# Tail of the feed-forward stage: deferred vector work as stepped generators, earlier reloads of the residual rows, and output for the first two row tiles built from a bias prefill plus an accumulating DMA

A Trainium2 kernel in Tile, reviewed for correctness before it was run.

## The reference

~~~python
import math
import jax, jax.numpy as jnp
from jax import lax
import numpy as np
D_MODEL = 1024
BATCH = 1
SEQ = 256
DEPTH = 1
DEC_BATCH = 1
DEC_SEQ = 256
PAST_LEN = 128
RET_HEADS = 4
RET_QK_DIM = 128
RET_V_DIM = 256
RET_QK_W = RET_HEADS * RET_QK_DIM
RET_V_W = RET_HEADS * RET_V_DIM
RET_CHUNK = 128
MLA_HEADS = 8
MLA_NOPE = 128
MLA_ROPE = 64
MLA_V = 128
Q_LORA = 256
KV_LORA = 128
MLA_QK = MLA_NOPE + MLA_ROPE
MLA_V_W = MLA_HEADS * MLA_V
Q_BLOCK = 128
IN_SPLITS = (RET_QK_W, RET_QK_W, RET_V_W, RET_V_W, Q_LORA, KV_LORA, MLA_ROPE, D_MODEL, D_MODEL)
IN_WIDTH = sum(IN_SPLITS)
D_FF = 2816
CONV_W = 3
ROPE_THETA = 10000.0
LN_EPS = 1e-5
RMS_EPS = 1e-6
DEEPNORM_ALPHA = (2.0 * DEPTH) ** 0.25
DEEPNORM_BETA = (8.0 * DEPTH) ** -0.25
kernel_name = "hybrid_retention_mla_convffn_encoder"
def _layernorm(x):
    xf = x.astype(jnp.float32)
    mu = jnp.mean(xf, axis=-1, keepdims=True)
    xc = xf - mu
    var = jnp.mean(xc * xc, axis=-1, keepdims=True)
    return (xc * lax.rsqrt(var + LN_EPS)).astype(x.dtype)
def _rmsnorm(x, g):
    xf = x.astype(jnp.float32)
    y = xf * lax.rsqrt(jnp.mean(xf * xf, axis=-1, keepdims=True) + RMS_EPS)
    return y.astype(x.dtype) * g
def _rope_tables(seq, dim):
    inv = 1.0 / (ROPE_THETA ** (jnp.arange(0, dim, 2, dtype=jnp.float32) / dim))
    ang = jnp.arange(seq, dtype=jnp.float32)[:, None] * inv[None, :]
    return jnp.cos(ang), jnp.sin(ang)
def _apply_rope(x, cos, sin):
    extra = x.ndim - 3
    c = cos.reshape(cos.shape[0], *([1] * extra), cos.shape[-1])
    s = sin.reshape(sin.shape[0], *([1] * extra), sin.shape[-1])
    xf = x.astype(jnp.float32)
    x1, x2 = jnp.split(xf, 2, axis=-1)
    return jnp.concatenate([x1 * c - x2 * s, x2 * c + x1 * s], axis=-1).astype(x.dtype)
def _retention_one_direction(q, k, v, log_gamma, strict):
    B, S, H, DK = q.shape
    DV = v.shape[-1]
    C = RET_CHUNK
    N = S // C
    qc = q.reshape(B, N, C, H, DK)
    kc = k.reshape(B, N, C, H, DK)
    vc = v.reshape(B, N, C, H, DV)
    idx = jnp.arange(C, dtype=jnp.float32)
    diff = idx[:, None] - idx[None, :]
    keep = (diff > 0) if strict else (diff >= 0)
    decay = jnp.where(keep[None], jnp.exp(log_gamma[:, None, None] * jnp.maximum(diff, 0.0)[None]), 0.0)
    scores = jnp.einsum('bnqhd,bnkhd->bnhqk', qc, kc) * decay[None, None]
    intra = jnp.einsum('bnhqk,bnkhe->bnqhe', scores, vc)
    q_decay = jnp.exp(log_gamma[None, :] * (idx[:, None] + 1.0))
    k_decay = jnp.exp(log_gamma[None, :] * (C - 1.0 - idx)[:, None])
    chunk_decay = jnp.exp(log_gamma * C)
    kv_chunk = jnp.einsum('bnchd,bnche->nbhde', kc * k_decay[None, None, :, :, None], vc)
    def step(state, kv_n):
        return chunk_decay[None, :, None, None] * state + kv_n, state
    _, states = lax.scan(step, jnp.zeros((B, H, DK, DV), jnp.float32), kv_chunk)
    cross = jnp.einsum('bnchd,nbhde->bnche', qc * q_decay[None, None, :, :, None], states)
    return (intra + cross).reshape(B, S, H, DV)
def _bidirectional_retention(q, k, v, decay_fwd, decay_bwd):
    dt = v.dtype
    qf, kf, vf = q.astype(jnp.float32), k.astype(jnp.float32), v.astype(jnp.float32)
    lg_f = jnp.log(jax.nn.sigmoid(decay_fwd.astype(jnp.float32)))
    lg_b = jnp.log(jax.nn.sigmoid(decay_bwd.astype(jnp.float32)))
    o_f = _retention_one_direction(qf, kf, vf, lg_f, False)
    o_b = jnp.flip(_retention_one_direction(jnp.flip(qf, 1), jnp.flip(kf, 1), jnp.flip(vf, 1), lg_b, True), 1)
    return (o_f + o_b).astype(dt)
def _mla_attention(q_nope, q_rope, k_nope, k_rope, v):
    B, S, H, _ = q_nope.shape
    NB = S // Q_BLOCK
    scale = MLA_QK ** -0.5
    def blockify(t):
        return jnp.moveaxis(t.reshape(B, NB, Q_BLOCK, *t.shape[2:]), 1, 0)
    def one_block(args):
        qn, qr = args
        s = jnp.einsum('bqhd,bkhd->bhqk', qn, k_nope) + jnp.einsum('bqhr,bkr->bhqk', qr, k_rope)
        p = jax.nn.softmax(s.astype(jnp.float32) * scale, axis=-1).astype(v.dtype)
        return jnp.einsum('bhqk,bkhe->bqhe', p, v)
    out = lax.map(one_block, (blockify(q_nope), blockify(q_rope)))
    return jnp.moveaxis(out, 0, 1).reshape(B, S, H * MLA_V)
def _dwconv3(a, w, b):
    ap = jnp.pad(a, ((0, 0), (1, 1), (0, 0)))
    return ap[:, :-2] * w[0] + ap[:, 1:-1] * w[1] + ap[:, 2:] * w[2] + b
def _encoder_layer(x, c, w_ada, b_ada, w_in, ret_decay_fwd, ret_decay_bwd, ret_gn_g, w_ret_o,
                   q_norm_g, kv_norm_g, w_uq, w_uk, w_uv, w_mla_o, w_out, ln1_g, ln1_b,
                   w_up, conv_w, conv_b, w_down, ln2_g, ln2_b):
    B, S, D = x.shape
    ada = jax.nn.silu(c) @ w_ada + b_ada
    sh1, sc1, g1, sh2, sc2, g2 = jnp.split(ada[:, None, :], 6, axis=-1)
    cos_r, sin_r = _rope_tables(S, RET_QK_DIM)
    cos_m, sin_m = _rope_tables(S, MLA_ROPE)
    h = _layernorm(x) * (1.0 + sc1) + sh1
    proj = h @ w_in
    offs, acc = [], 0
    for w in IN_SPLITS[:-1]:
        acc += w
        offs.append(acc)
    rq, rk, rv, rg, dq, dkv, kr, gA, gB = jnp.split(proj, offs, axis=-1)
    rq = _apply_rope(rq.reshape(B, S, RET_HEADS, RET_QK_DIM), cos_r, sin_r)
    rk = _apply_rope(rk.reshape(B, S, RET_HEADS, RET_QK_DIM), cos_r, sin_r) * (RET_QK_DIM ** -0.5)
    rv = rv.reshape(B, S, RET_HEADS, RET_V_DIM)
    ro = _bidirectional_retention(rq, rk, rv, ret_decay_fwd, ret_decay_bwd)
    ro = _layernorm(ro).reshape(B, S, RET_V_W) * ret_gn_g
    y_a = (jax.nn.silu(rg) * ro) @ w_ret_o
    cq = _rmsnorm(dq, q_norm_g)
    qm = (cq @ w_uq).reshape(B, S, MLA_HEADS, MLA_QK)
    q_nope, q_rope = qm[..., :MLA_NOPE], _apply_rope(qm[..., MLA_NOPE:], cos_m, sin_m)
    ckv = _rmsnorm(dkv, kv_norm_g)
    k_nope = (ckv @ w_uk).reshape(B, S, MLA_HEADS, MLA_NOPE)
    v_m = (ckv @ w_uv).reshape(B, S, MLA_HEADS, MLA_V)
    k_rope = _apply_rope(kr, cos_m, sin_m)
    y_b = _mla_attention(q_nope, q_rope, k_nope, k_rope, v_m) @ w_mla_o
    merged = jax.nn.sigmoid(gA) * y_a + jax.nn.sigmoid(gB) * y_b
    f = merged @ w_out
    x = _layernorm(DEEPNORM_ALPHA * x + (1.0 + g1) * f) * ln1_g + ln1_b
    h = _layernorm(x) * (1.0 + sc2) + sh2
    a, bgate = jnp.split(h @ w_up, 2, axis=-1)
    a = _dwconv3(a, conv_w, conv_b)
    y = (jax.nn.gelu(a, approximate=False) * bgate) @ w_down
    x = _layernorm(DEEPNORM_ALPHA * x + (1.0 + g2) * y) * ln2_g + ln2_b
    return x
def setup_inputs(seed: int = 0) -> dict:
    key = jax.random.key(seed)
    ks = jax.random.split(key, 32)
    nrm = lambda k, shp, s: jax.random.normal(k, shp, jnp.float32) * s
    L, D = DEPTH, D_MODEL
    base_decay = jnp.log(2.0 ** (5.0 + jnp.arange(RET_HEADS, dtype=jnp.float32)) - 1.0)
    return {
        "x_prompt": nrm(ks[0], (BATCH, SEQ, D), 1.0),
        "x_sample": nrm(ks[1], (DEC_BATCH, DEC_SEQ, D), 1.0),
        "c_prompt": nrm(ks[2], (BATCH, D), 1.0),
        "c_sample": nrm(ks[3], (DEC_BATCH, D), 1.0),
        "w_ada": nrm(ks[4], (L, D, 6 * D), 0.1 * D ** -0.5),
        "b_ada": nrm(ks[5], (L, 6 * D), 0.01),
        "w_in": nrm(ks[6], (L, D, IN_WIDTH), D ** -0.5),
        "ret_decay_fwd": base_decay[None] + nrm(ks[7], (L, RET_HEADS), 0.01),
        "ret_decay_bwd": base_decay[None] + nrm(ks[8], (L, RET_HEADS), 0.01),
        "ret_gn_g": 1.0 + nrm(ks[9], (L, RET_V_W), 0.01),
        "w_ret_o": nrm(ks[10], (L, RET_V_W, D), RET_V_W ** -0.5),
        "q_norm_g": 1.0 + nrm(ks[11], (L, Q_LORA), 0.01),
        "kv_norm_g": 1.0 + nrm(ks[12], (L, KV_LORA), 0.01),
        "w_uq": nrm(ks[13], (L, Q_LORA, MLA_HEADS * MLA_QK), Q_LORA ** -0.5),
        "w_uk": nrm(ks[14], (L, KV_LORA, MLA_HEADS * MLA_NOPE), KV_LORA ** -0.5),
        "w_uv": nrm(ks[15], (L, KV_LORA, MLA_V_W), KV_LORA ** -0.5),
        "w_mla_o": nrm(ks[16], (L, MLA_V_W, D), MLA_V_W ** -0.5),
        "w_out": nrm(ks[17], (L, D, D), DEEPNORM_BETA * D ** -0.5),
        "ln1_g": 1.0 + nrm(ks[18], (L, D), 0.01),
        "ln1_b": nrm(ks[19], (L, D), 0.01),
        "w_up": nrm(ks[20], (L, D, 2 * D_FF), D ** -0.5),
        "conv_w": nrm(ks[21], (L, CONV_W, D_FF), CONV_W ** -0.5),
        "conv_b": nrm(ks[22], (L, D_FF), 0.01),
        "w_down": nrm(ks[23], (L, D_FF, D), DEEPNORM_BETA * D_FF ** -0.5),
        "ln2_g": 1.0 + nrm(ks[24], (L, D), 0.01),
        "ln2_b": nrm(ks[25], (L, D), 0.01),
    }
def reference(x_prompt, x_sample, c_prompt, c_sample, w_ada, b_ada, w_in, ret_decay_fwd, ret_decay_bwd,
              ret_gn_g, w_ret_o, q_norm_g, kv_norm_g, w_uq, w_uk, w_uv, w_mla_o, w_out, ln1_g, ln1_b,
              w_up, conv_w, conv_b, w_down, ln2_g, ln2_b):
    params = (w_ada, b_ada, w_in, ret_decay_fwd, ret_decay_bwd, ret_gn_g, w_ret_o, q_norm_g, kv_norm_g,
              w_uq, w_uk, w_uv, w_mla_o, w_out, ln1_g, ln1_b, w_up, conv_w, conv_b, w_down, ln2_g, ln2_b)
    y_prompt, y_sample = x_prompt, x_sample
    for l in range(DEPTH):
        layer_params = [p[l] for p in params]
        y_prompt = _encoder_layer(y_prompt, c_prompt, *layer_params)
        y_sample = _encoder_layer(y_sample, c_sample, *layer_params)
    return (y_prompt, y_sample)
_first_inputs = setup_inputs
def setup_inputs(seed=0):
    import zlib
    import numpy as np
    out = dict(_first_inputs(seed))
    spreads = {}
    factors = {'b_ada': 5.94,
     'ret_gn_g': 200.0,
     'q_norm_g': 33.517,
     'kv_norm_g': 36.656,
     'ln1_g': 183.349,
     'ln1_b': 180.105,
     'conv_b': 200.0,
     'ln2_g': 186.977,
     'ln2_b': 183.159,
     'w_up': 4.435,
     'conv_w': 5.713,
     'w_down': 4.445}
    for name, (base, spread) in spreads.items():
        noise = np.random.default_rng([zlib.crc32(name.encode()), seed]).standard_normal(out[name].shape)
        drawn = base * np.exp(spread * noise) if base else spread * noise
        out[name] = __import__('jax').numpy.asarray(drawn.astype(out[name].dtype))
    for name, factor in factors.items():
        out[name] = (out[name] * factor).astype(out[name].dtype)
    return out
_narrow_inputs = setup_inputs
def setup_inputs(seed=0):
    out = dict(_narrow_inputs(seed))
    wider = {'ret_gn_g': 5.52, 'ln1_g': 5.34, 'ln1_b': 5.21, 'ln2_g': 6.44, 'ln2_b': 6.44}
    for name, times in wider.items():
        mean = out[name].mean()
        out[name] = (mean + times * (out[name] - mean)).astype(out[name].dtype)
    return out
_drawn_inputs = setup_inputs
def setup_inputs(seed=0):
    import zlib
    import numpy as np
    out = dict(_drawn_inputs(seed))
    spreads = {}
    factors = {}
    for name, (base, spread) in spreads.items():
        noise = np.random.default_rng([zlib.crc32(name.encode()), seed]).standard_normal(out[name].shape)
        drawn = base * np.exp(spread * noise) if base else spread * noise
        out[name] = __import__('jax').numpy.asarray(drawn.astype(out[name].dtype))
    for name, factor in factors.items():
        out[name] = (out[name] * factor).astype(out[name].dtype)
    return out
~~~

## The kernel before

This version passed the check below.

Parts that the change does not touch are left out, as marked.

~~~python
import math
from contextlib import ExitStack
import numpy as np
import concourse.bass as bass
import concourse.tile as tile
from concourse import mybir
from concourse._compat import with_exitstack
F32 = mybir.dt.float32
F32R = mybir.dt.float32r
AF = mybir.ActivationFunctionType
ALU = mybir.AluOpType
AX = mybir.AxisListType
PSUM = bass.MemoryType.PSUM
DRAM = bass.MemoryType.DRAM
PE = mybir.EngineType.PE
FILL_MLA, FILL_RET = 0.46, 7.0
EARLY_GA = 1
NP = 11
WARM_FIRST, WARM_THEN, WARM_FLIP = 9, 16, {1: 5, 3: 2}
IN_ORDER = {PE, mybir.EngineType.Activation, mybir.EngineType.DVE}
D = 1024
S = 256
T = 512
NK = D // 128
HR = 4
HM = 8
DFF = 2816
NF = DFF // 128
OFF_RQ, OFF_RK, OFF_RV, OFF_RG, OFF_DQ, OFF_GA, OFF_GB = 0, 512, 1024, 2048, 3072, 3520, 4544
LATENT = 448
ALPHA = 2.0 ** 0.25
LN_EPS = 1e-5
RMS_EPS = 1e-6
SCALE_M = 192.0 ** -0.5
_CONSTS = {}
# ... lines 36 to 64 left out
_CTAB, _CWHERE = _const_table()
N_CONST = _CTAB.shape[1]
def drain(gen):
    for _ in gen:
        pass
def interleave(main, filler, ratio):
# ... lines 71 to 79 left out
    drain(filler)
def chain(*gens):
    for g in gens:
        yield from g
@with_exitstack
def encoder_kernel(ctx: ExitStack, tc: tile.TileContext, ins, outs):
    nc = tc.nc
    T_BUFS = 72
    cpool = ctx.enter_context(tc.tile_pool(name="cpool", bufs=1))
    tpool = ctx.enter_context(tc.tile_pool(name="tpool", bufs=T_BUFS))
    wpool = ctx.enter_context(tc.tile_pool(name="wpool", bufs=1))
    spool = ctx.enter_context(tc.tile_pool(name="spool", bufs=4))
    pspool = ctx.enter_context(tc.tile_pool(name="pspool", bufs=8, space=PSUM))
    dpool = ctx.enter_context(tc.tile_pool(name="dpool", bufs=1, space=DRAM))
    def t512(dt, name):
        return tpool.tile([128, 512], dt, tag="t", name=name)
    def ps512(name):
        return pspool.tile([128, 512], F32, tag="ps", name=name)
    def small(cols, name):
        return spool.tile([128, cols], F32, tag=f"s{cols}", name=name, bufs=8)
# ... lines 100 to 104 left out
    last_split = []
    def sub(out, a, b, eng=None):
        return (eng or dve).tensor_tensor(out=out, in0=a, in1=b, op=ALU.subtract)
    def mul(out, a, b, eng=None):
        (eng or dve).tensor_tensor(out=out, in0=a, in1=b, op=ALU.mult)
    def add(out, a, b, eng=None):
        (eng or dve).tensor_tensor(out=out, in0=a, in1=b, op=ALU.add)
    def split_into(hi, lo, src, eng=None):
# ... lines 113 to 125 left out
    cst = cpool.tile([128, 128], F32, name="cst")
    tabs = [t512(F32, f"tab{i}") for i in range(4)]
    C = {k: tabs[(a - 128) // 512][:, (a - 128) % 512:(a - 128) % 512 + b - a] if a else cst for k, (a, b) in _CWHERE.items()}
    c16 = cpool.tile([16, 128], F32, name="c16")
# ... lines 130 to 133 left out
    b_rows = cpool.tile([6 * NK, 128], F32, name="b_rows")
# ... lines 135 to 141 left out
    def w_raw(pieces, cols, name):
        raw = wpool.tile([128, 2048], F32, tag="raw", name=name + "_r", bufs=2)
# ... lines 144 to 146 left out
    def w_tiles(name):
        return (wpool.tile([128, 2048], F32R, tag="whi", name=name + "_h", bufs=2),
                wpool.tile([128, 2048], F32R, tag="wlo", name=name + "_l", bufs=2))
# ... lines 150 to 196 left out
    vec_rows = cpool.tile([n_vec, 128], F32, name="vec_rows")
    dbase = cpool.tile([128, 1], F32, name="dbase")
# ... lines 199 to 208 left out
    ones_f = cpool.tile([128, 128], F32, name="ones_f")
    dve.memset(ones_f, 1.0)
    ones = cpool.tile([128, 128], F32R, name="ones")
    dve.tensor_copy(ones, ones_f)
    c16s = cpool.tile([16, 128], F32, name="c16s")
    act.activation(c16s, c16, AF.Silu)
    csil = cpool.tile([128, 2, NK], F32, name="csil")
    c32 = cpool.tile([128, NK, 32], F32, name="c32")
    dve.memset(c32, 0.0)
    bT = cpool.tile([128, 6, NK], F32, name="bT")
# ... lines 219 to 232 left out
    half_m = cpool.tile([128, 4], F32, name="half_m")
# ... lines 234 to 239 left out
    def ln_mv(parts, name):
        st = spool.tile([128, 12], F32, tag="st", name=name + "_st", bufs=6)
# ... lines 242 to 266 left out
    vecs = cpool.tile([128, n_vec], F32, name="vecs")
# ... lines 268 to 275 left out
    sh1 = cpool.tile([128, NK, 2], F32, name="sh1")
    sc1 = cpool.tile([128, NK, 2], F32, name="sc1")
# ... lines 278 to 300 left out
    def modulated(ps_of, sc, sh, k, groups, dst, name, on_act, between=None):
        for g in groups:
            src = ps_of(g)
            cols = slice(g * 256, (g + 1) * 256)
            f = spool.tile([128, 256], F32, tag="mod", name=f"{name}{k}_{g}", bufs=4)
# ... lines 306 to 344 left out
    dscr = dpool.tile([128, 16], F32, name="dscr")
    def decay_start():
        euler = cpool.tile([128, 1], F32, name="euler")
# ... lines 348 to 351 left out
        dtab = cpool.tile([128, 16], F32, name="dtab")
# ... lines 353 to 356 left out
    def decay_tile(h):
        d = t512(F32, f"decay{h}")
        for kt in range(2):
            src = bass.AP(dscr.tensor, dscr.offset + h * 512 + kt * 128, [[1, 128], [1, 256]])
            nc.gpsimd.dma_start(d[:, kt * 256:(kt + 1) * 256], src)
        return d
    sh2 = cpool.tile([128, NK, 2], F32, name="sh2")
    sc2 = cpool.tile([128, NK, 2], F32, name="sc2")
    gates = {}
    def ada_chunk(which, cc):
        col = which * D + cc * 512
        acc = [t512(F32, f"acc{which}_{cc}_{g}") for g in range(2)]
        for kq in range(4):
            for k in range(2):
                raw = t512(F32, f"araw{which}_{cc}_{kq}_{k}")
                nc.sync.dma_start(raw, w_ada[:, kq * 2 + k, col:col + 512])
                for g in range(2):
                    s = csil[:, g, kq * 2 + k:kq * 2 + k + 1]
                    if kq == 0 and k == 0:
                        dve.tensor_scalar(out=acc[g], in0=raw, scalar1=s, scalar2=None, op0=ALU.mult)
                    else:
                        dve.scalar_tensor_tensor(out=acc[g], in0=raw, scalar=s, in1=acc[g],
                                                 op0=ALU.mult, op1=ALU.add)
            yield 0.0
        parts = [split(acc[g], f"accp{which}_{cc}_{g}") for g in range(2)]
        if which in (2, 5):
            bb = t512(F32, f"bb{which}_{cc}")
            nc.gpsimd.dma_start(bb, ins["b_ada"][:, col:col + 512].to_broadcast([128, 512]))
        yield 0.0
        yield 0.0
        for g in range(2):
            ps = ps512(f"ps_sum{which}_{cc}_{g}")
            pe.matmul(ps, ones, parts[g][0], start=True, stop=False)
            pe.matmul(ps, ones, parts[g][1], start=False, stop=True)
            full = t512(F32, f"ada{which}_{cc}_{g}")
            if which in (2, 5):
                dve.scalar_tensor_tensor(out=full, in0=ps, scalar=1.0, in1=bb, op0=ALU.add, op1=ALU.add)
                if which == 5:
                    act.mul(full, full, 1.0 / ALPHA)
                gates[which, g, cc] = full
            else:
                blocks = full.rearrange("p (k f) -> p k f", k=4)
                mul(blocks, ps.rearrange("p (k f) -> p k f", k=4), ident.unsqueeze(1).to_broadcast([128, 4, 128]))
                v = small(4, f"adv{which}_{cc}_{g}")
                dve.reduce_sum(out=v, in_=blocks, axis=AX.X)
                dst, one = (sh2, 0.0) if which == 3 else (sc2, 1.0)
                ks = slice(cc * 4, cc * 4 + 4)
                dve.scalar_tensor_tensor(out=dst[:, ks, g], in0=v, scalar=one, in1=bT[:, which, ks], op0=ALU.add, op1=ALU.add)
        yield 0.86
    with tc.manual_schedule(engines={PE}):
# ... lines 407 to 424 left out
        def gate_b():
            for j in range(1, 4):
                wc = gb_w1[0] if j == 1 else k_cols(w_in, 0, NK, OFF_GB + j * 256, 256, f"wgb{j}")
                for i in range(2):
                    f = 2 * j + i
# ... lines 430 to 437 left out
        def gate_a(js):
            for j in js:
                wc = k_cols(w_in, 0, NK, OFF_GA + j * 256, 256, f"wga{j}")
                for i in range(2):
# ... lines 442 to 448 left out
                    if j < EARLY_GA:
                        act.copy(gA[f], ps)
                    else:
                        act.activation(gA[f], ps, AF.Sigmoid)
        fill_b = chain(gate_b(), gate_a(range(EARLY_GA)))
        def take(gen, cost):
            got = 0.0
            while got < cost:
                try:
                    got += next(gen)
                except StopIteration:
                    return
        with tc.manual_schedule(engines=IN_ORDER - {PE}):
# ... lines 462 to 470 left out
            ada_done(0)
            h_tile(0, lambda: lat_lo(0))
            lat_hi(1)
            h_tile(1, lambda: lat_lo(1))
            flip_x(4)
            flip_x(5)
# ... lines 477 to 486 left out
            for q in range(1, 4):
# ... lines 488 to 499 left out
                if q == 1:
                    gb_part(0, (1,))
                    flip_x(6)
                    flip_x(7)
                else:
                    gb_part(2 * q - 2)
                if q == 2:
# ... lines 507 to 516 left out
        for t in range(4):
            p = ps_lat[t]
            sq = spool.tile([128, 256], F32, tag="mod", name=f"sq{t}", bufs=4)
            ms = small(2, f"ms{t}")
            act.activation(sq, p[:, 0:256], AF.Square, scale=1.0 / 16.0, accum_out=ms[:, 0:1])
            sq = spool.tile([128, 256], F32, tag="mod", name=f"sqk{t}", bufs=4)
            act.activation(sq[:, :128], p[:, 256:384], AF.Square, scale=128.0 ** -0.5, accum_out=ms[:, 1:2])
            rs = rstd_of(ms, RMS_EPS, 2, f"rms{t}")
            lt = t512(F32, f"lat{t}")
            kr = p[:, 384:448]
            ct, st = C["cost"][:, (t % 2) * 64:(t % 2) * 64 + 64], C["sint"][:, (t % 2) * 64:(t % 2) * 64 + 64]
            t1, t2 = small(64, f"kr1_{t}"), small(64, f"kr2_{t}")
            mul(t1, kr, ct)
            mul(t2[:, 0:32], kr[:, 32:64], st[:, 0:32])
            mul(t2[:, 32:64], kr[:, 0:32], st[:, 32:64])
            add(lt[:, 384:448], t1, t2)
            dve.tensor_scalar(out=lt[:, 0:256], in0=p[:, 0:256], scalar1=rs[:, 0:1], scalar2=None, op0=ALU.mult)
            dve.tensor_scalar(out=lt[:, 256:384], in0=p[:, 256:384], scalar1=rs[:, 1:2], scalar2=None, op0=ALU.mult)
            lat.append(lt)
        take(fill_b, 8.0)
# ... lines 537 to 547 left out
        KL = [t512(F32R, f"KL{i}") for i in range(2)]
# ... lines 549 to 554 left out
        act.copy(K2[64:128], ps[0:64])
        sub(KL[0][0:64], ps[0:64], as32(K2[0:64]))
        act.copy(KL[1][64:128], as32(KL[0][0:64]))
        take(fill_b, 2.6)
# ... lines 559 to 563 left out
        def rope(ps, cos, sin, block, name):
            a, b = t512(F32, name + "_a"), t512(F32, name + "_b")
            n = block // 2
            for p0 in range(0, 128, block):
                for i, o in ((p0, p0 + n), (p0 + n, p0)):
                    act.copy(b[o:o + n], ps[i:i + n])
            mul(halves(a), halves(ps), cos.unsqueeze(1).to_broadcast([128, 2, 256]))
            mul(halves(b), halves(b), sin.unsqueeze(1).to_broadcast([128, 2, 256]))
            add(a, a, b)
            return a
        def mla_proj(j):
# ... lines 575 to 586 left out
            for i in range(2):
# ... lines 588 to 595 left out
                if i == 0:
# ... lines 597 to 600 left out
                    act.copy(qa[0:64], qr[0:64])
                    sub(qa[64:128], qr[0:64], as32(qa[0:64]))
                    act.copy(qb[64:128], qr[64:128])
                    sub(qb[0:64], qr[64:128], as32(qb[64:128]))
                    yield 1.3
            v = []
# ... lines 607 to 660 left out
        DF, DW = 2, 4
        def mla():
            units = [(h, g) for h in range(HM) for g in range(2)]
            projs = {j: mla_proj(j) for j in range(4)}
            yield from projs[0]
            for n in range(len(units) + DW):
                if n < len(units):
                    scores(*units[n])
                    yield 1.1
                if n % 4 == 0 and n // 4 + 1 < 4:
                    nxt = projs[n // 4 + 1]
                if n // 4 + 1 < 4:
                    for _ in range(2):
                        c = next(nxt, None)
                        if c is not None:
                            yield c
                if 0 <= n - DF < len(units):
                    flip(*units[n - DF])
                    yield 0.44
                if n // 4 + 1 < 4:
                    c = next(nxt, None) if n % 4 < 3 else None
                    if c is not None:
                        yield c
                    if n % 4 == 3:
                        for c in nxt:
                            yield c
                if 0 <= n - DW:
                    weigh(*units[n - DW])
                    yield 0.65
                if n % 2 and n > 2:
                    next(sums, None)
        later = chain(*[ada_chunk(w, c) for w in (4, 3, 2) for c in range(2)])
        w_down = ins["w_down"][0].rearrange("(k p) f -> p k f", p=128)
        wsum = {(j, i): dpool.tile([128, 528], F32, name=f"wsum{j}_{i}")[:, :512] for j in range(1, 5) for i in range(NP)}
        def presums():
            def block(r, c, i):
                return w_down[:, 2 * i + r, c * 512:(c + 1) * 512]
            def move(dst, src, **kw):
                tc.keep_in_program_order(nc.gpsimd.dma_start(dst, src, **kw))
            def first(i):
                for j, (r, c) in ((1, (0, 1)), (2, (1, 1)), (3, (1, 1)), (4, (1, 0))):
                    move(wsum[j, i], block(r, c, i))
            def second(i):
                move(wsum[1, i], block(0, 0, i), accum_op=ALU.add)
                move(wsum[3, i], block(0, 1, i), accum_op=ALU.add)
            def third(i):
                move(wsum[2, i], wsum[1, i], accum_op=ALU.add)
            def fourth(i):
                move(wsum[4, i], wsum[2, i], accum_op=ALU.add)
            for n in range(NP + 3):
                for d, f in ((3, fourth), (2, third), (1, second), (0, first)):
                    if 0 <= n - d < NP:
                        f(n - d)
                yield
# ... lines 715 to 718 left out
        def out_b():
            for gate in gB + gA[:2 * EARLY_GA]:
                tc.keep_in_program_order(act.activation(gate, gate, AF.Sigmoid))
            for j in range(4):
                wc = k_cols(w_mla_o, 0, NK, j * 256, 256, f"wmo{j}")
                for i in range(2):
                    f = 2 * j + i
                    ps = ps512(f"ps_yb{f}")
                    feat(wc, NK, i * 128, attn, ps)
                    mul(gB[f], gB[f], ps)
                    yB[f] = gB[f]
                    yield 5.2
        ret = {}
        def ret_proj(h):
# ... lines 733 to 738 left out
            qk = []
            for i, (cs, sn) in enumerate((("cosq", "sinq"), ("cosk", "sink"))):
                ps = ps512(f"ps_rqk{h}_{i}")
                feat(wc, NK, i * 128, hT, ps)
# ... lines 743 to 767 left out
        def ret_scores(h, g):
# ... lines 769 to 774 left out
            f = t512(F32, f"sd{h}_{g}")
            mul(halves(f), halves(ps), halves(dec)[:, :, ::-1])
            sd[h, g] = split(f, f"sds{h}_{g}")
        def ret_out(h, g):
# ... lines 779 to 787 left out
            for qt in range(2):
                st = spool.tile([128, 12], F32, tag="st", name=f"lnr{h}_{g}_{qt}_st", bufs=6)
# ... lines 790 to 792 left out
        def ret_norm(h):
            mv = ret_mv.pop(h)
            rs = rstd_of(mv[:, :, :, 1], LN_EPS, 4, f"lnr{h}")
            nb = small(4, f"lnr{h}_nb")
            dve.scalar_tensor_tensor(out=halves(nb), in0=mv[:, :, :, 0], scalar=-1.0, in1=halves(rs), op0=ALU.mult, op1=ALU.mult)
            for g in range(2):
                ps, r = ron[h, g], t512(F32, f"ro{h}_{g}")
                for qt in range(2):
                    n, cols = 2 * g + qt, slice(qt * 256, (qt + 1) * 256)
                    act.activation(r[:, cols], ps[:, cols], AF.Identity, scale=rs[:, n:n + 1], bias=nb[:, n:n + 1])
                ron[h, g] = r
        def ret_flip(h):
# ... lines 805 to 831 left out
        def with_later(gen):
            cost = 0.0
            for c in gen:
                yield c
                cost += c
                if cost > 5.0:
                    cost = 0.0
                    next(later, None)
                    next(sums, None)
        drain(with_later(out_b()))
        drain(with_later(ret_proj(0)))
        for h in range(HR):
            nxt = ret_proj(h + 1) if h + 1 < HR else gate_a(range(EARLY_GA, 4))
            interleave(ret_core(h), with_later(nxt), 6.0 if h + 1 < HR else FILL_RET)
        w_ret_o = ins["w_ret_o"][0].rearrange("(k p) f -> p k f", p=128)
        merged = [None] * NK
        w_out = ins["w_out"][0].rearrange("(k p) f -> p k f", p=128)
        wo = [[None, None] for _ in range(NK)]
        def load_wo(k4, c):
            raw = w_raw(lambda raw: [(kf(raw, 4, 512), w_out[:, k4 * 4:k4 * 4 + 4, c * 512:(c + 1) * 512])], 2048, f"wo{k4}_{c}")
            for k in range(4):
                wo[k4 * 4 + k][c] = split(raw[:, k * 512:(k + 1) * 512], f"wo{k4 * 4 + k}_{c}")
        wro = [k_cols(w_ret_o, 0, NK, 0, 256, "wro0")]
        for j in range(4):
# ... lines 856 to 858 left out
            pss = [ps512(f"ps_ya{2 * j + i}") for i in range(2)]
            for ks in ((range(6), range(6, NK)) if j == 0 else ()):
                for i in range(2):
                    for k in ks:
                        mm3(pss[i], cut(wc, slice(None), k, slice(i * 128, i * 128 + 128)), roT[k], k == 0, k == NK - 1)
            for i in range(2):
                f = 2 * j + i
                ps = pss[i]
                if j:
                    feat(wc, NK, i * 128, roT, ps)
                next(later, None)
                mul(gA[f], gA[f], ps)
                add(gA[f], gA[f], yB[f])
                merged[f] = split(gA[f], f"mg{f}")
            load_wo(j // 2, j % 2)
        wo_done = list(last_split)
        drain(later)
        def row_tile(nm, c, name):
            r = t512(F32, name)
            nc.gpsimd.dma_start(r, ins[nm][:, c * 512:(c + 1) * 512].to_broadcast([128, 512]))
            return r
        ln1g = [row_tile("ln1_g", c, f"ln1g{c}") for c in range(2)]
        ln1b = [row_tile("ln1_b", c, f"ln1b{c}") for c in range(2)]
        x1d = dpool.tile([T, D], F32, name="x1d")
        xn2, scale2 = {}, {}
        def residual(ps, xr, gate, name):
            u = t512(F32, name)
            mul(u, ps, gate)
            dve.scalar_tensor_tensor(out=xr, in0=xr, scalar=ALPHA, in1=u, op0=ALU.mult, op1=ALU.add)
            return u
        def mix_out(t):
            g = t // 2
            xr, us = [], []
            for c in range(2):
                r = t512(F32, f"xr{t}_{c}")
                nc.gpsimd.dma_start(r, x_rows(t)[:, c * 512:(c + 1) * 512])
                xr.append(r)
            pss = [ps512(f"ps_f{t}_{c}") for c in range(2)]
            for c in range(2):
                for k in range(NK):
                    if t == 3 and c == 1 and k == 4:
                        h2_group(0)
                        scale2[2]()
                    mm3(pss[c], cut(merged[k], slice(None), slice(t * 128, t * 128 + 128)), wo[k][c], k == 0, k == NK - 1)
                us.append(residual(pss[c], xr[c], gates[2, g, c], f"u{t}_{c}"))
            mv, rs = ln_mv(xr, f"ln1_{t}")
            for c in range(2):
                dve.scalar_tensor_tensor(out=xr[c], in0=xr[c], scalar=mv[:, 0:1], in1=ln1g[c], op0=ALU.subtract, op1=ALU.mult)
            for c in range(2):
                dve.scalar_tensor_tensor(out=xr[c], in0=xr[c], scalar=rs, in1=ln1b[c], op0=ALU.mult, op1=ALU.add)
                nc.sync.dma_start(x1d[t * 128:(t + 1) * 128, c * 512:(c + 1) * 512], xr[c])
            rs, nb = ln_stats(xr, f"ln2_{t}")
            def scale():
                for c in range(2):
                    r = act.activation(xn2[t][c], xr[c], AF.Identity, scale=rs, bias=nb)
                    if t == 2:
                        tc.keep_in_program_order(r)
            xn2[t], scale2[t] = us if t == 3 else xr, scale
            if t != 2:
                scale()
        h2T = [(t512(F32R, f"h2_{k}_h"), t512(F32R, f"h2_{k}_l")) for k in range(NK)]
        def h2_group(g):
            for kp in range(4):
# ... lines 922 to 927 left out
                for i in range(2):
                    modulated(lambda _: ps[:, i * 256:(i + 1) * 256], sc2, sh2, 2 * kp + i, (g,), h2T[2 * kp + i], "h2m", (0, 1))
        for t in range(4):
            mix_out(t)
        w_up = ins["w_up"][0].rearrange("(k p) f -> p k f", p=128)
        gT = [None] * NF
        later2 = chain(*[ada_chunk(5, c) for c in range(2)])
        def up_weights(f, small_tiles=False):
            def pieces(raw):
# ... lines 937 to 939 left out
            if not small_tiles:
                wc = tuple(kf(w, NK, 256) for w in w_chunk(pieces, 2048, f"wup{f}"))
                return lambda k, i: cut(wc, slice(None), k, slice(i * 128, i * 128 + 128))
            raw = w_raw(pieces, 2048, f"wup{f}")
            parts = [split(raw[:, m * 512:(m + 1) * 512], f"wup{f}_{m}") for m in range(4)]
            return lambda k, i: cut(parts[k // 2], slice(None), slice(k % 2 * 256 + i * 128, k % 2 * 256 + i * 128 + 128))
        def up_mm(wc, pa, pb, cols, between=None):
            for i, p in enumerate((pa, pb)):
                if i and between:
                    between()
                for k in range(NK):
# ... lines 951 to 953 left out
        A = {}
        def half_split(src, name, neg=False):
            w = t512(F32R, name)
            if neg:
                act.mul(w[:, T1], src, -1.0)
                dve.scalar_tensor_tensor(out=w[:, T2], in0=src, scalar=-1.0, in1=as32(w[:, T1]), op0=ALU.mult, op1=ALU.subtract)
            else:
                split_into(w[:, T1], w[:, T2], src)
            return w
        def g_pair(i):
            lo, hi = gT[2 * i], gT[2 * i + 1]
            A[2, i] = half_split(hi[:, T1], f"ga12_{i}")
            sub(lo[:, T2], lo[:, T2], hi[:, T2])
            sub(lo[:, T1], lo[:, T1], lo[:, T2])
            A[5, i] = half_split(lo[:, T2], f"gs1_{i}")
            sub(hi[:, T1], hi[:, T1], lo[:, T1])
            A[6, i] = half_split(lo[:, T1], f"gs2_{i}")
            A[3, i] = half_split(hi[:, T1], f"gs4_{i}")
            sub(hi[:, T1], hi[:, T2], lo[:, T1])
        def late_split(p, i):
            if (p, i) not in A:
                hi = gT[2 * i + 1]
                A[p, i] = half_split({7: hi[:, T1], 4: hi[:, T2]}[p], f"gp{p}_{i}", p == 4)
        def up_act(f, pa, pb):
# ... lines 978 to 980 left out
            dve.scalar_tensor_tensor(out=av_[:, :, 1:256], in0=pv[:, :, 0:255], scalar=convw[:, 0, f:f + 1],
                                     in1=av_[:, :, 1:256], op0=ALU.mult, op1=ALU.add)
            dve.scalar_tensor_tensor(out=av_[:, :, 0:255], in0=pv[:, :, 1:256], scalar=convw[:, 2, f:f + 1],
                                     in1=av_[:, :, 0:255], op0=ALU.mult, op1=ALU.add)
            act.activation(a, a, AF.Gelu)
            mul(a, a, pb)
            gT[f] = a
        def up_done(f):
            if f % 2 == 0:
                A[1, f // 2] = half_split(gT[f][:, T1], f"ga11_{f // 2}")
            else:
                g_pair(f // 2)
        def wd(r, c, i):
            return w_down[:, 2 * i + r, c * 512:(c + 1) * 512]
        def pp_weights(i0, n):
            return w_chunk(lambda raw: [(raw[:, (2 * m + r) * 512:(2 * m + r + 1) * 512], wd(r, 0, i0 + m))
                                        for m in range(n) for r in range(2)], 1024 * n, f"wp{i0}")
        def prod(bank, p, i, s, wc, c0, start, stop, skip=False):
            a = A[p, i]
            mm3(bank, (a[:, s * 128:s * 128 + 128], a[:, 256 + s * 128:384 + s * 128]), cut(wc, slice(None), slice(c0, c0 + 512)),
                start, stop, skip)
        def pp_mm(i0, n, wc):
            for m in range(n):
                for r in range(2):
                    for s in range(2):
                        prod(b12[r][s], 1 + r, i0 + m, s, wc, (2 * m + r) * 512, i0 + m == 0, i0 + m == NP - 1)
        EARLY = 3
        early = []
        for f in range(EARLY):
            with tc.issue_after(wo_done[0]), tc.issue_after(wo_done[1]):
                wc = up_weights(f, f == EARLY - 1)
            pa, pb = ps512(f"ps_a{f}"), ps512(f"ps_b{f}")
            up_mm(wc, pa, pb, slice(0, 256), (lambda: h2_group(1)) if f == EARLY - 1 else None)
            early.append((wc, pa, pb))
        for f in range(EARLY):
            wc, pa, pb = early[f]
            up_mm(wc, pa, pb, slice(256, 512))
            up_act(f, pa, pb)
            up_done(f)
        b12 = None
        for f in range(EARLY, NF - 1):
            wc = up_weights(f)
            pa, pb = ps512(f"ps_a{f}"), ps512(f"ps_b{f}")
            up_mm(wc, pa, pb, slice(0, 512))
            up_act(f, pa, pb)
            up_done(f)
            if f >= 4:
                next(later2, None)
            if f % 4 == 1 and f >= 5:
                if b12 is None:
                    b12 = [[ps512(f"ps_d{r}_{s}") for s in range(2)] for r in (1, 2)]
                pp_mm((f - 5) // 2, 2, pp_weights((f - 5) // 2, 2))
        drain(later2)
        x2 = [[None, None] for _ in range(4)]
        st2 = [spool.tile([128, 12], F32, tag="st2", name=f"st2_{t}", bufs=4) for t in range(4)]
        ln2g, ln2b = [], []
        def x1_rows(t, c):
            return x1d[t * 128:(t + 1) * 128, c * 512:(c + 1) * 512]
        def load_x2(t, c):
            x2[t][c] = t512(F32, f"x2_{t}_{c}")
            nc.sync.dma_start(x2[t][c], x1_rows(t, c))
        def load_ln2():
            for c in range(2):
                ln2g.append(row_tile("ln2_g", c, f"ln2g{c}"))
                ln2b.append(row_tile("ln2_b", c, f"ln2b{c}"))
        def gated(t, c, part, name, sign=1.0):
            u = t512(F32, f"{name}{t}_{c}")
            if sign > 0:
                mul(u, part, gates[5, t // 2, c])
            else:
                dve.scalar_tensor_tensor(out=u, in0=part, scalar=sign, in1=gates[5, t // 2, c], op0=ALU.mult, op1=ALU.mult)
            return u
        def to_x(t, c, part, name, sign=1.0):
            nc.gpsimd.dma_start(x1_rows(t, c), gated(t, c, part, name, sign), accum_op=ALU.add)
        def finish(t, c, ps, more):
            add(more, more, ps)
            to_x(t, c, more, "v")
        def stats2(t, c):
            dve.bn_stats(out=st2[t][:, 6 * c:6 * c + 6], in_=x2[t][c])
        def norm_out(t, queues):
            mv = small(2, f"mv2_{t}")
            dve.bn_aggr(out=mv, in_=st2[t])
            rs = rstd_of(mv[:, 1:2], LN_EPS / ALPHA ** 2, 1, f"ln3_{t}")
            dst = outs[t // 2][0, (t % 2) * 128:(t % 2) * 128 + 128, :]
            for cc in range(2):
                y = x2[t][cc]
                dve.scalar_tensor_tensor(out=y, in0=y, scalar=mv[:, 0:1], in1=ln2g[cc], op0=ALU.subtract, op1=ALU.mult)
            for cc in range(2):
                y = x2[t][cc]
                dve.scalar_tensor_tensor(out=y, in0=y, scalar=rs, in1=ln2b[cc], op0=ALU.mult, op1=ALU.add)
                queues[cc].dma_start(dst[:, cc * 512:(cc + 1) * 512], y)
        CH = [(0, 4), (4, 4), (8, 3)]
        def job_weights(p, i0, n):
            def src(i):
                return wd(1, 1, i) if p == 3 else wsum[{5: 1, 6: 2, 7: 3, 4: 4}[p], i]
            return w_chunk(lambda raw: [(raw[:, m * 512:(m + 1) * 512], src(i0 + m)) for m in range(n)], 512 * n, f"w{p}_{i0}")
        jobs = [("pp", 8, 2), (5, 0, 4), (5, 4, 4), ("pp", 10, 1), (5, 8, 3)]
        jobs += [(p, i0, n) for p in (6, 3, 7, 4) for i0, n in CH]
        at = {(p, i0): j for j, (p, i0, n) in enumerate(jobs)}
        banks, v, v0, w, n7 = {}, [None] * 2, [None] * 2, [None] * 2, [None] * 2
        def bank_of(p):
            key = {3: 5, 4: 7}.get(p, p)
            if key not in banks:
                banks[key] = [ps512(f"ps_d{key}_{s}") for s in range(2)]
            return banks[key]
        def keep(dst, src, name):
            for s in range(2):
                dst[s] = t512(F32, f"{name}{s}")
                act.copy(dst[s], src[s])
        def v_sum(s):
            sub(v[s], banks[6][s], v[s])
            add(w[s], v[s], w[s])
        def rest(t, c, part, sign):
            (sub if sign < 0 else add)(x2[t][c], x2[t][c], gated(t, c, part, "vr"))
            stats2(t, c)
        def norm_first(t):
            for c in range(2):
                stats2(t, c)
            norm_out(t, (nc.gpsimd, nc.gpsimd))
        todo = []
        todo += [(at["pp", 10], 1.4, lambda s=s: finish(s, 0, b12[1][s], v0[s])) for s in range(2)]
        todo += [(at[6, 8], 1.4, lambda s=s: v_sum(s)) for s in range(2)]
        todo += [(at[5, 8], 0.37, lambda i=i: late_split(7, i)) for i in range(NP)]
        todo += [(at[6, 8], 0.75, lambda s=s: to_x(2 + s, 0, v[s], "va", -1.0)) for s in range(2)]
        todo += [(at[6, 8], 0.69, lambda s=s: to_x(2 + s, 1, w[s], "va")) for s in range(2)]
        todo += [(at[3, 8], 1.4, lambda s=s: finish(s, 1, banks[5][s], v[s])) for s in range(2)]
        todo += [(at[5, 8], 0.37, lambda i=i: late_split(4, i)) for i in range(NP)]
        todo += [(at[7, 0], 0.1, lambda: [load_x2(2 + s, 1) for s in range(2)])]
        todo += [(at[7, 8], 2.1, lambda s=s: rest(2 + s, 1, n7[s], 1)) for s in range(2)]
        todo += [(at[7, 4], 0.1, lambda: [load_x2(s, c) for s in range(2) for c in range(2)])]
        todo += [(at[7, 8], 0.1, lambda: [load_x2(2 + s, 0) for s in range(2)])]
        todo += [(at[7, 8], 4.9, lambda s=s: norm_first(s)) for s in range(2)]
        def job_mm(j, ss=range(2)):
            p, i0, n = jobs[j]
            if p == "pp":
                return pp_mm(i0, n, wj[j])
            for s in ss:
                for m in range(n):
                    i = i0 + m
                    prod(bank_of(p)[s], p, i, s, wj[j], m * 512, i == 0 and p not in (3, 4), i == NP - 1, p in (5, 3, 7, 4))
        def job_weights_of(j):
            p, i0, n = jobs[j]
            wj[j] = pp_weights(i0, n) if p == "pp" else job_weights(p, i0, n)
        wj = {}
        with tc.manual_schedule(engines=IN_ORDER):
            f = NF - 1
            wc = up_weights(f)
            pa, pb = ps512(f"ps_a{f}"), ps512(f"ps_b{f}")
            up_mm(wc, pa, pb, slice(0, 512))
            job_weights_of(0)
            up_act(f, pa, pb)
            for j, (p, i0, n) in enumerate(jobs):
                cost = 0.0
                if j - 1 == at["pp", 10]:
                    keep(v, b12[0], "dv")
                    keep(v0, b12[0], "dv0_")
                if j - 1 == at[5, 8]:
                    keep(w, banks[5], "dw")
                if j - 1 == at[7, 8]:
                    keep(n7, banks[7], "dn")
                if j + 1 < len(jobs):
                    job_weights_of(j + 1)
                    cost += 2.3 if jobs[j + 1][2] == 4 or jobs[j + 1][1:] == (8, 2) else 1.75
                if j == 6:
                    load_ln2()
                if p in (7, 4):
                    for i in range(i0, i0 + n):
                        late_split(p, i)
                if (p, i0) not in ((4, 4), (4, 8)):
                    job_mm(j)
                elif i0 == 8:
                    for s in range(2):
                        job_mm(j - 1, (s,))
                        job_mm(j, (s,))
                if j == 0:
                    up_done(f)
                    continue
                room = n * (4 if p == "pp" else 2) * 0.68
                for item in list(todo):
                    after, c, what = item
                    if after < j and (cost + c <= room or (p, i0) == (4, 8)):
                        what()
                        cost += c
                        todo.remove(item)
            for s in range(2):
                rest(2 + s, 0, banks[7][s], -1)
                norm_out(2 + s, (nc.sync, nc.scalar if s else nc.sync))
_INS = ["x_prompt", "x_sample", "c_prompt", "c_sample", "w_ada", "b_ada", "w_in", "ret_decay_fwd", "ret_decay_bwd",
        "ret_gn_g", "w_ret_o", "q_norm_g", "kv_norm_g", "w_uq", "w_uk", "w_uv", "w_mla_o", "w_out", "ln1_g", "ln1_b",
        "w_up", "conv_w", "conv_b", "w_down", "ln2_g", "ln2_b"]
_OUTS = [((1, 256, 1024), "float32"), ((1, 256, 1024), "float32")]
def kernel(**inputs):
    import concourse.bacc as _bacc
    from concourse.bass_utils import run_bass_kernel_spmd as _run
    nc = _bacc.Bacc("TRN2", target_bir_lowering=False, num_devices=1)
    arrays, args = {}, {}
    for name in _INS + ["cst"]:
        a = _CTAB if name == "cst" else np.ascontiguousarray(inputs[name])
        arrays[f"in_{name}_dram"] = a
        args[name] = nc.dram_tensor(f"in_{name}_dram", a.shape, mybir.dt.from_np(a.dtype), kind="ExternalInput").ap()
    outs = [nc.dram_tensor(f"out_{i}_dram", shape, mybir.dt.from_np(np.dtype(dtype)), kind="ExternalOutput").ap()
            for i, (shape, dtype) in enumerate(_OUTS)]
    with tile.TileContext(nc, schedule_with_timeline_sim=True) as tc:
        encoder_kernel(tc, args, outs)
    r = _run(nc, [arrays], core_ids=[0])
    return tuple(r.results[0][f"out_{i}_dram"] for i in range(len(_OUTS)))
~~~

## The change

The change spreads the deferred element-wise work of the last matmul jobs more evenly. Each todo item becomes a generator that yields after about one instruction, so the vector queue fills the room beside each job without overshooting it by more than one step. The second column half of row tiles 0 and 1 is now added in SBUF, not through an accumulating DMA into `x1d`, and the `x2` reloads are pinned to fixed jobs. For these two row tiles `ln2_b` is written to the output early and the scaled rows are added on top by DMA, with the last scaling moved to the scalar engine.

~~~diff
--- before.py
+++ after.py
@@ -1042,8 +1042,10 @@
         def load_ln2():
             for c in range(2):
                 ln2g.append(row_tile("ln2_g", c, f"ln2g{c}"))
                 ln2b.append(row_tile("ln2_b", c, f"ln2b{c}"))
+                for t in range(2):
+                    nc.gpsimd.dma_start(out_rows(t, c), ln2b[c])
         def gated(t, c, part, name, sign=1.0):
             u = t512(F32, f"{name}{t}_{c}")
             if sign > 0:
                 mul(u, part, gates[5, t // 2, c])
@@ -1051,25 +1053,43 @@
                 dve.scalar_tensor_tensor(out=u, in0=part, scalar=sign, in1=gates[5, t // 2, c], op0=ALU.mult, op1=ALU.mult)
             return u
         def to_x(t, c, part, name, sign=1.0):
             nc.gpsimd.dma_start(x1_rows(t, c), gated(t, c, part, name, sign), accum_op=ALU.add)
+        def finish_far(t, c, ps, more):
+            add(more, more, ps)
+            yield 0.69
+            to_x(t, c, more, "v")
+            yield 0.69
         def finish(t, c, ps, more):
             add(more, more, ps)
-            to_x(t, c, more, "v")
+            yield 0.69
+            u = gated(t, c, more, "v")
+            yield 0.69
+            add(x2[t][c], x2[t][c], u)
+            yield 0.69
+            stats2(t, c)
+            yield 0.69
         def stats2(t, c):
             dve.bn_stats(out=st2[t][:, 6 * c:6 * c + 6], in_=x2[t][c])
-        def norm_out(t, queues):
+        def norm_out(t, queues=None):
             mv = small(2, f"mv2_{t}")
             dve.bn_aggr(out=mv, in_=st2[t])
             rs = rstd_of(mv[:, 1:2], LN_EPS / ALPHA ** 2, 1, f"ln3_{t}")
-            dst = outs[t // 2][0, (t % 2) * 128:(t % 2) * 128 + 128, :]
+            yield 0.4
             for cc in range(2):
                 y = x2[t][cc]
                 dve.scalar_tensor_tensor(out=y, in0=y, scalar=mv[:, 0:1], in1=ln2g[cc], op0=ALU.subtract, op1=ALU.mult)
-            for cc in range(2):
+                if queues is None:
+                    act.mul(y, y, rs)
+                    nc.gpsimd.dma_start(out_rows(t, cc), y, accum_op=ALU.add)
+                yield 0.75
+            for cc in range(2) if queues else ():
                 y = x2[t][cc]
                 dve.scalar_tensor_tensor(out=y, in0=y, scalar=rs, in1=ln2b[cc], op0=ALU.mult, op1=ALU.add)
-                queues[cc].dma_start(dst[:, cc * 512:(cc + 1) * 512], y)
+                queues[cc].dma_start(out_rows(t, cc), y)
+                yield 0.75
+        def out_rows(t, c):
+            return outs[t // 2][0, (t % 2) * 128:(t % 2) * 128 + 128, c * 512:(c + 1) * 512]
         CH = [(0, 4), (4, 4), (8, 3)]
         def job_weights(p, i0, n):
             def src(i):
                 return wd(1, 1, i) if p == 3 else wsum[{5: 1, 6: 2, 7: 3, 4: 4}[p], i]
@@ -1088,29 +1108,33 @@
                 dst[s] = t512(F32, f"{name}{s}")
                 act.copy(dst[s], src[s])
         def v_sum(s):
             sub(v[s], banks[6][s], v[s])
+            yield 0.69
             add(w[s], v[s], w[s])
+            yield 0.69
         def rest(t, c, part, sign):
-            (sub if sign < 0 else add)(x2[t][c], x2[t][c], gated(t, c, part, "vr"))
+            u = gated(t, c, part, "vr")
+            yield 0.69
+            (sub if sign < 0 else add)(x2[t][c], x2[t][c], u)
+            yield 0.69
             stats2(t, c)
-        def norm_first(t):
-            for c in range(2):
-                stats2(t, c)
-            norm_out(t, (nc.gpsimd, nc.gpsimd))
+            yield 0.69
+        def one(cost, f, *a):
+            f(*a)
+            yield cost
+        def lazy(make):
+            yield from make()
         todo = []
-        todo += [(at["pp", 10], 1.4, lambda s=s: finish(s, 0, b12[1][s], v0[s])) for s in range(2)]
-        todo += [(at[6, 8], 1.4, lambda s=s: v_sum(s)) for s in range(2)]
-        todo += [(at[5, 8], 0.37, lambda i=i: late_split(7, i)) for i in range(NP)]
-        todo += [(at[6, 8], 0.75, lambda s=s: to_x(2 + s, 0, v[s], "va", -1.0)) for s in range(2)]
-        todo += [(at[6, 8], 0.69, lambda s=s: to_x(2 + s, 1, w[s], "va")) for s in range(2)]
-        todo += [(at[3, 8], 1.4, lambda s=s: finish(s, 1, banks[5][s], v[s])) for s in range(2)]
-        todo += [(at[5, 8], 0.37, lambda i=i: late_split(4, i)) for i in range(NP)]
-        todo += [(at[7, 0], 0.1, lambda: [load_x2(2 + s, 1) for s in range(2)])]
-        todo += [(at[7, 8], 2.1, lambda s=s: rest(2 + s, 1, n7[s], 1)) for s in range(2)]
-        todo += [(at[7, 4], 0.1, lambda: [load_x2(s, c) for s in range(2) for c in range(2)])]
-        todo += [(at[7, 8], 0.1, lambda: [load_x2(2 + s, 0) for s in range(2)])]
-        todo += [(at[7, 8], 4.9, lambda s=s: norm_first(s)) for s in range(2)]
+        todo += [(at["pp", 10], lazy(lambda s=s: finish_far(s, 0, b12[1][s], v0[s]))) for s in range(2)]
+        todo += [(at[5, 8], one(0.37, late_split, 7, i)) for i in range(4)]
+        todo += [(at[6, 8], v_sum(s)) for s in range(2)]
+        todo += [(at[6, 8], lazy(lambda s=s: one(0.75, to_x, 2 + s, 0, v[s], "va", -1.0))) for s in range(2)]
+        todo += [(at[6, 8], lazy(lambda s=s: one(0.69, to_x, 2 + s, 1, w[s], "va"))) for s in range(2)]
+        todo += [(at[3, 8], lazy(lambda s=s: finish(s, 1, banks[5][s], v[s]))) for s in range(2)]
+        todo += [(at[5, 8], one(0.37, late_split, p, i)) for p in (7, 4) for i in range(NP) if p == 4 or i > 3]
+        todo += [(at[3, 8], chain(one(0.69, stats2, s, 0), norm_out(s))) for s in range(2)]
+        todo += [(at[7, 8], lazy(lambda s=s: rest(2 + s, 1, n7[s], 1))) for s in range(2)]
         def job_mm(j, ss=range(2)):
             p, i0, n = jobs[j]
             if p == "pp":
                 return pp_mm(i0, n, wj[j])
@@ -1142,8 +1166,20 @@
                     job_weights_of(j + 1)
                     cost += 2.3 if jobs[j + 1][2] == 4 or jobs[j + 1][1:] == (8, 2) else 1.75
                 if j == 6:
                     load_ln2()
+                if j == at[3, 0]:
+                    for s in range(2):
+                        load_x2(s, 1)
+                if j == at[3, 8]:
+                    for s in range(2):
+                        load_x2(s, 0)
+                if j == at[7, 4]:
+                    for s in range(2):
+                        load_x2(2 + s, 1)
+                if j == at[7, 8]:
+                    for s in range(2):
+                        load_x2(2 + s, 0)
                 if p in (7, 4):
                     for i in range(i0, i0 + n):
                         late_split(p, i)
                 if (p, i0) not in ((4, 4), (4, 8)):
@@ -1155,17 +1191,22 @@
                 if j == 0:
                     up_done(f)
                     continue
                 room = n * (4 if p == "pp" else 2) * 0.68
-                for item in list(todo):
-                    after, c, what = item
-                    if after < j and (cost + c <= room or (p, i0) == (4, 8)):
-                        what()
+                while todo and cost < room:
+                    k = next((k for k, (after, _) in enumerate(todo) if after < j), None)
+                    if k is None:
+                        break
+                    c = next(todo[k][1], None)
+                    if c is None:
+                        del todo[k]
+                    else:
                         cost += c
-                        todo.remove(item)
+            for _, what in todo:
+                drain(what)
             for s in range(2):
-                rest(2 + s, 0, banks[7][s], -1)
-                norm_out(2 + s, (nc.sync, nc.scalar if s else nc.sync))
+                drain(rest(2 + s, 0, banks[7][s], -1))
+                drain(norm_out(2 + s, (nc.sync, nc.scalar if s else nc.sync)))
 _INS = ["x_prompt", "x_sample", "c_prompt", "c_sample", "w_ada", "b_ada", "w_in", "ret_decay_fwd", "ret_decay_bwd",
         "ret_gn_g", "w_ret_o", "q_norm_g", "kv_norm_g", "w_uq", "w_uk", "w_uv", "w_mla_o", "w_out", "ln1_g", "ln1_b",
         "w_up", "conv_w", "conv_b", "w_down", "ln2_g", "ln2_b"]
 _OUTS = [((1, 256, 1024), "float32"), ((1, 256, 1024), "float32")]
~~~

## The check

The check is the build for the chip, then a run in the instruction-level simulator with its race detector on. The run must end, and the outputs must be finite and agree with the reference within bounds. The ways it can end:

A. it passes
B. a data race: two accesses to the same memory (SBUF, PSUM or DRAM) that nothing orders, a PSUM bank conflict among them
C. a semaphore race: a wait that different increments can meet, or an increment or clear that is not ordered with a wait and can change what the wait sees
D. deadlock or hang: instructions wait on each other for ever, whether the build finds the cycle, the simulator stops, or the run times out
E. NaN or inf turns up in an output or on the way
F. wrong values: finite, but they differ from the reference by more than the check allows
G. a read of memory that was never written or still holds another tile's data, or an access out of bounds
H. the build refuses the kernel: no space, an operand or instruction that the hardware rules do not allow, or a check of the builder such as low-precision accumulation
I. the chip stops the program with an error

## The review, before the run

**Two writes to the output (least trusted).** `load_ln2` now issues `nc.gpsimd.dma_start(out_rows(t, c), ln2b[c])` for t = 0, 1. `norm_out` later issues `nc.gpsimd.dma_start(out_rows(t, cc), y, accum_op=ALU.add)` on the same bytes. The Trainium skill, "DMA: Bandwidth & Descriptors", says that a shared queue does not order such a pair; a completion wait must.

No data path orders them by accident. `y` comes from `x2`, `ln2g`, `mv` and `rs`, and the prefill only reads `ln2b`. `x1d` and `wsum` are `dpool` tiles with an access history, but `outs` are kernel arguments. Safety rests on the framework tracking write-after-write on argument tensors too. If it does not, the first symptom is a DRAM race. In time the pair is far apart: the prefill is at j = 6, the accumulates at j = 12 to 14.

**Trip count of the todo list.** Jobs 3, 4, 7, 10 and 13 are pp10, (5,8), (6,8), (3,8) and (7,8).
- j=4: room 4.08, start 2.3. `finish_far(0)` completes and `finish_far(1)` does its add (4.37).
- j=5: `to_x` for row 1, then `late_split(7, 0..6)`.
- j=6 and j=7: the other late splits, through `late_split(4, 10)`.
- j=8: both `v_sum`, then `to_x(2, 0)`. j=9: the other three `to_x`.
- j=11: `finish(0)` and the first step of `finish(1)`.
- j=12: the rest of `finish(1)`, then `stats2(0, 0)` and `norm_out(0)` up to its first accumulate.
- j=13: `norm_out(0)` ends and `norm_out(1)` starts. j=14: `norm_out(1)` ends, then `rest(2, 1)`. j=15: `rest(3, 1)`.

The list is empty before j=16. Each pass adds cost or deletes an item, so the `while` ends.

**Reloads against accumulates in `x1d`.** Rows (s,1) get no accumulate any more, so loading at j=8 is right. Rows (s,0) load at j=10, after `finish_far` at j=4 and 5. Rows (2+s,1) load at j=12 and (2+s,0) at j=13, after the `to_x` calls at j=8 and 9. The tracked tile `x1d` orders each pair.

**Late binding.** `v0[s]`, `v[s]`, `w[s]`, `n7[s]` and `banks[5]` are read inside `lazy` or a generator body, after the matching `keep`. `v[s]` is overwritten by `finish` only after `v_sum` and both `to_x` items, by list order and by `after`. `x2[s][1]` exists from j=8 and is used from j=11 on.

**PSUM.** `b12[1]` is read out at j=4, earlier than before. `banks[6]` is read at j=8. `banks[5]` is read at j=11, after job 10. `banks[7]` is copied to `n7` at the top of j=14, before job 14 accumulates into it. The eight slots cover b12 (4), d5 (2) and pa/pb (2), and pa/pb free two for d6.

**Slots of tag "t".** The peak after the h2 tiles die is near j=6: up to 11 A6, 11 A3, 11 A7, 6 A4, about 5 remaining `hi`, 4 gates, 4 ln2, 2 v and 2 w. That is 56 plus a few temporaries against 72. The four earlier `x2` tiles arrive when `hi` and A6 are gone. No slot cycle is visible.

**Statistics.** `finish` writes the c=1 half of `st2[s]` and `stats2(s, 0)` the other half, both before `bn_aggr`. `st2` has four tiles in four slots.

**Operands and numerics.** `act.mul(y, y, rs)` takes a [128,1] scale; the Trainium skill, "ScalarE: Activation LUTs", allows a per-partition scale. `(x-mean)*g*rs` plus a prefilled b is the same sum in fp32. The accumulate is issued from gpsimd, as it must be. `for cc in range(2) if queues else ():` parses as intended, and the last `drain(...)` calls run the generators for rows 2 and 3.

Every suspicion but the output pair is closed by the code. That pair is closed only if dependencies on argument tensors are tracked, which looks more likely than not.

A 0.67, B 0.18, C 0.01, D 0.03, E 0.03, F 0.04, G 0.01, H 0.02, I 0.01.

Forecast: A.

## The result

The version passed the check.

## An earlier try

An earlier version of this change read memory that it had not written, or went out of bounds:

~~~text
RuntimeError: Attempt to read data for sbuf tensor st2_0_7233 (id: 1066) accessed memory that's partially uninitialized
~~~

From that version to this one:

~~~diff
--- before.py
+++ after.py
@@ -1126,19 +1126,19 @@
             yield from make()
         todo = []
         todo += [(at["pp", 10], lazy(lambda s=s: finish_far(s, 0, b12[1][s], v0[s]))) for s in range(2)]
         todo += [(at[5, 8], one(0.37, late_split, 7, i)) for i in range(4)]
         todo += [(at[6, 8], v_sum(s)) for s in range(2)]
         todo += [(at[6, 8], lazy(lambda s=s: one(0.75, to_x, 2 + s, 0, v[s], "va", -1.0))) for s in range(2)]
         todo += [(at[6, 8], lazy(lambda s=s: one(0.69, to_x, 2 + s, 1, w[s], "va"))) for s in range(2)]
         todo += [(at[3, 8], lazy(lambda s=s: finish(s, 1, banks[5][s], v[s]))) for s in range(2)]
         todo += [(at[5, 8], one(0.37, late_split, p, i)) for p in (7, 4) for i in range(NP) if p == 4 or i > 3]
-        todo += [(at[3, 8], norm_out(s)) for s in range(2)]
+        todo += [(at[3, 8], chain(one(0.69, stats2, s, 0), norm_out(s))) for s in range(2)]
         todo += [(at[7, 8], lazy(lambda s=s: rest(2 + s, 1, n7[s], 1))) for s in range(2)]
         def job_mm(j, ss=range(2)):
             p, i0, n = jobs[j]
             if p == "pp":
                 return pp_mm(i0, n, wj[j])
             for s in ss:
                 for m in range(n):
                     i = i0 + m
                     prod(bank_of(p)[s], p, i, s, wj[j], m * 512, i == 0 and p not in (3, 4), i == NP - 1, p in (5, 3, 7, 4))
~~~

## Which parts matter

Each of these was run through the same check:

- the change without its part at lines 1046 to 1046 (from `def gated(t, c, part, name, sign=1.0):`) of the kernel before: produced NaN or inf ("output 0 (1, 256, 1024): relative error nan (under 2e-2 is asked for); farthest at (0, 0, 0): nan for -290.28338623046875; 262144 of 262144 elements are not finite / output 1 (1, 256, 1024): relative error 5.533e-06 (under 2e-2 is asked for); farthest at (0, 145, 231): 137.71298217773438 for 137.69088745117188")
- the change without its part at lines 1146 to 1167 (from `if p in (7, 4):`) of the kernel before: was refused by the build ("ValueError: not enough values to unpack (expected 3, got 2) /   line 1208, in kernel: encoder_kernel(tc, args, outs) /   line 1184, in encoder_kernel: after, c, what = item")

## Why

**Both statistics halves exist before they are read.** `norm_out` calls `dve.bn_aggr(out=mv, in_=st2[t])` over all 12 columns. `stats2(t, c)` writes only six, `st2[t][:, 6 * c:6 * c + 6]`. For rows 0 and 1, `finish(s, 1, ...)` now writes columns 6 to 11, and the old `norm_first`, which wrote both halves, is gone. Columns 0 to 5 come only from `chain(one(0.69, stats2, s, 0), norm_out(s))`. The earlier try had a bare `norm_out(s)` there and stopped with "accessed memory that's partially uninitialized" on `st2_0_7233`. That run decides it: this one item separates the two versions. Rows 2 and 3 get c=1 from the `rest` item in the list and c=0 from `drain(rest(2 + s, 0, ...))`.

**The accumulating store has a base to add to.** `nc.gpsimd.dma_start(out_rows(t, cc), y, accum_op=ALU.add)` reads the output before writing it. The base is written in `load_ln2` by `nc.gpsimd.dma_start(out_rows(t, c), ln2b[c])`, for `t in range(2)` and both columns. Without those lines, all 262144 elements of output 0 were not finite, while output 1 stayed at 5.533e-06. So the prefill supplies both the bias and the initial contents, for output 0 alone.

**Prefill before accumulate.** The prefill is issued at j=6; the accumulates fall in j=12 to 14. Distance in the code is not an order. `IN_ORDER` holds PE, Activation and DVE, not gpsimd, and these DMAs lack the `keep_in_program_order` that `presums` uses. No data links them either, since `y` does not depend on `ln2b`. The race detector raised nothing, and a prefill landing last would have left bare `ln2_b`, which correct values exclude. A tracked dependency on the output tensor is the likely reason. No instruction listing shows it.

**Reloads and accumulates in `x1d`.** Rows (s, 1) receive no accumulate any more, because `finish` adds in SBUF, so loading them at j=8 is right. Rows (s, 0) load at j=10, after both `finish_far` items have issued their `to_x`, at j=4 and j=5. Rows (2+s, 1) and (2+s, 0) load at j=12 and j=13, after the four `to_x` items at j=8 and j=9. A reload placed before its `to_x` in code would miss that term and give finite wrong values (not run).

**Values bound late.** When `todo` is built, `banks` is empty and `v`, `v0`, `w` and `n7` hold `None`. `lazy(lambda s=s: ...)` delays `banks[5][s]` and `v[s]` until the first step. `v_sum(s)` and `norm_out(s)` need no wrapper, since their only argument is an index and their bodies run only when stepped. A bare `finish(s, 1, banks[5][s], v[s])` would fail while the list is built (not run).

**`v[s]` is used in turn.** `v_sum` forms it, two `to_x` items follow, then `finish` overwrites it with `add(more, more, ps)`. The order of the list keeps this, since the loop takes the first eligible item and the first group (`after` 7) is eligible whenever `finish` (`after` 10) is.

**List and loop changed together.** With the part at lines 1146 to 1167 left out, the build stopped at `after, c, what = item`, since items now have two fields. That part also holds the reloads and the final drains, so the run says nothing about those separately.

The evidence does not settle which mechanism orders the prefill and the accumulate, nor how many slots of tag "t" stay free.

## On a chip

The pass leaves open whether the accumulate waits on silicon for the prefill's full completion. The Trainium skill, "DMA: Bandwidth & Descriptors", says that a shared queue or engine does not order two DMAs on the same bytes and that an accumulate reads its destination and writes it later. No generated wait is shown for this pair.

## The review in hindsight

The forecast was right. The statistics step decided one of the risky places: "`finish` writes the c=1 half of `st2[s]` and `stats2(s, 0)` the other half, both before `bn_aggr`" names the step, `stats2(s, 0)`, that the earlier try lacked. The walk through the jobs is sound: the room and cost sums put the `to_x` items before the reloads of the rows they change, and `finish` after the last other use of `v[s]`.

The output pair was correctly named as least trusted, and the review rightly said that the code alone does not close it. One argument there has no weight: "In time the pair is far apart". Two facts in the code bear on it and went unmentioned: gpsimd is not in `IN_ORDER`, and the prefill is not wrapped in `keep_in_program_order`. Together they leave a tracked dependency as the likely order. The review also did not say that the prefill is needed for finite output, which the run without it showed.

## What to carry to other kernels

When a helper that wrote several parts of a buffer is split into queued steps, list each part of the buffer and name the step that writes it before the reader; here one missing half of `st2` was enough to stop the run. When a store becomes an accumulating store, find the write that gives the destination its first value and check that it covers every row and column. Then ask what orders that write before the accumulate, because the DMA page says a shared queue does not.
